# A change to a kernel

A Trainium2 kernel in raw Bass for eight cores. Each change is traced through the code before it is run; then its result is given, and at the end why.

## The inputs

From the reference program:

~~~python
D_MODEL = 1024
BATCH = 2
SEQ = 8192
DEPTH = 1
GRID_W = 64
CTX_LEN = 256
HEAD_DIM = 64
N_Q_HEADS = 8
N_KV_HEADS = 2
GQA_GROUP = N_Q_HEADS // N_KV_HEADS
WINDOW = 128
BLOCK = 128
ROPE_BASE = 10000.0
ROPE_PAIRS = HEAD_DIM // 4
N_GMLP_GROUPS = 8
GMLP_GROUP_DIM = 64
GMLP_WIDTH = N_GMLP_GROUPS * GMLP_GROUP_DIM
CHUNK = 128
FFN_HIDDEN = ((8 * D_MODEL // 3 + 255) // 256) * 256
Q_W = N_Q_HEADS * HEAD_DIM
KV_W = N_KV_HEADS * HEAD_DIM
IN_SPLITS = (Q_W, Q_W + KV_W, Q_W + 2 * KV_W, Q_W + 2 * KV_W + GMLP_WIDTH,
             Q_W + 2 * KV_W + 2 * GMLP_WIDTH, Q_W + 2 * KV_W + 2 * GMLP_WIDTH + D_MODEL)
IN_W = Q_W + 2 * KV_W + 2 * GMLP_WIDTH + 2 * D_MODEL
LN_EPS = 1e-5
NEG_INF = -1e30
DEEPNORM_ALPHA = (2 * DEPTH) ** 0.25
DEEPNORM_BETA = (8 * DEPTH) ** -0.25
kernel_name = 'hybrid_window_gqa_gmlp_dit_block'
def setup_inputs(seed: int = 0) -> dict:
    key = jax.random.key(seed)
    ks = jax.random.split(key, 21)
    f32 = jnp.float32
    def nrm(k, shape, s):
        return jax.random.normal(k, shape, f32) * s
    return {
        'x': nrm(ks[0], (BATCH, SEQ, D_MODEL), 1.0),
        'c': nrm(ks[1], (BATCH, D_MODEL), 1.0),
        'ctx': nrm(ks[2], (BATCH, CTX_LEN, D_MODEL), 1.0),
        'c_ctx': nrm(ks[3], (D_MODEL,), 1.0),
        'w_ada': nrm(ks[4], (DEPTH, D_MODEL, 6 * D_MODEL), 0.5 * D_MODEL ** -0.5),
        'b_ada': nrm(ks[5], (DEPTH, 6 * D_MODEL), 0.02),
        'w_in': nrm(ks[6], (DEPTH, D_MODEL, IN_W), D_MODEL ** -0.5),
        'attn_sink': nrm(ks[7], (DEPTH, N_Q_HEADS), 0.5),
        'gmlp_ln_g': 1.0 + nrm(ks[8], (DEPTH, GMLP_WIDTH), 0.02),
        'gmlp_ln_b': nrm(ks[9], (DEPTH, GMLP_WIDTH), 0.02),
        'w_spatial': nrm(ks[10], (DEPTH, N_GMLP_GROUPS, CHUNK, CHUNK), CHUNK ** -0.5),
        'b_spatial': 1.0 + nrm(ks[11], (DEPTH, N_GMLP_GROUPS, CHUNK), 0.02),
        'w_branch_a': nrm(ks[12], (DEPTH, Q_W, D_MODEL), Q_W ** -0.5),
        'w_branch_b': nrm(ks[13], (DEPTH, GMLP_WIDTH, D_MODEL), GMLP_WIDTH ** -0.5),
        'w_out': nrm(ks[14], (DEPTH, D_MODEL, D_MODEL), DEEPNORM_BETA * D_MODEL ** -0.5),
        'ln1_g': 1.0 + nrm(ks[15], (DEPTH, D_MODEL), 0.02),
        'ln1_b': nrm(ks[16], (DEPTH, D_MODEL), 0.02),
        'w_ffn_in': nrm(ks[17], (DEPTH, D_MODEL, 2 * FFN_HIDDEN), D_MODEL ** -0.5),
        'w_ffn_out': nrm(ks[18], (DEPTH, FFN_HIDDEN, D_MODEL), DEEPNORM_BETA * FFN_HIDDEN ** -0.5),
        'ln2_g': 1.0 + nrm(ks[19], (DEPTH, D_MODEL), 0.02),
        'ln2_b': nrm(ks[20], (DEPTH, D_MODEL), 0.02),
    }
~~~

## The kernel

This version passes the check below. Parts that the changes do not touch are left out, as marked.

~~~python
import numpy as np
from contextlib import ExitStack
import concourse.bass as bass
import concourse.mybir as mybir
from concourse.bass_utils import run_bass_kernel_spmd
F32 = mybir.dt.float32
BF16 = mybir.dt.bfloat16
AF = mybir.ActivationFunctionType
ALU = mybir.AluOpType
NCORES = 8
D = 1024
T = 2048
NT = 16
TH = 2304
NTH = 18
CTX = 256
FFH = 2816
NF = 22
FG = 2
NR = NF // FG
ALPHA = 2.0 ** 0.25
EPS = 1e-5
SEQ = 8192
KB = 1024
ARENA_BYTES = 207 * KB
CELL = 32
BANK = 2048
# ... lines 28 to 31 left out
    def __init__(self):
        self.calls = []
    def __getattr__(self, name):
        def f(*a, **kw):
            self.calls.append((name, a, kw))
            return self
        return f
class Graph:
    ENG = ('pe', 'act', 'dve', 'pool', 'sp')
    ENGINES = 16.0
    MARGIN = 2.0
    PEMARGIN = 0.2
    XMARGIN = 0.15
    def __init__(self):
        self.ops = []
        self.cells = {}
    @staticmethod
    def is_ap(x):
        return hasattr(x, 'ap') and hasattr(x, 'offset') and hasattr(x, 'tensor')
# ... lines 51 to 76 left out
    def free(ap):
        n = 1
        for s, k in list(ap.ap)[1:]:
            n *= int(k)
        return n
# ... lines 82 to 156 left out
        def dep(i, hard):
            if i is not None and i != o.id:
                deps[i] = deps.get(i, False) or hard
# ... lines 160 to 218 left out
        def nxt(e):
            t = free[e]
            while pend[e] and pend[e][0][0] <= t:
                r, p, i = heapq.heappop(pend[e])
                heapq.heappush(avail[e], (p, i))
            if avail[e]:
                return t
            if pend[e]:
                return pend[e][0][0]
            return None
        queues = {'sp': [], 'pool': []}
        now = [0.0]
        def release(i, t_dma):
            for s in ops[i].succ:
                q = ops[s]
                if q.deps[i] and t_dma is not None:
                    q.ready = max(q.ready, t_dma + (self.MARGIN if q.eng != 'sp' else 0.0))
                elif not q.deps[i] and t_dma is None:
                    q.ready = max(q.ready, free[ops[i].eng])
                else:
                    continue
                q.npred -= 1
                if q.npred == 0:
                    heapq.heappush(pend[q.eng], (q.ready, q.prio, q.id))
        def dma_next():
            heads = [q[0] for q in queues.values() if q]
            act = [h for h in heads if h[0] <= now[0] + 1e-9]
            ev = [h[0] for h in heads if h[0] > now[0] + 1e-9]
            if act:
                ev.append(now[0] + min(h[1] for h in act) * sum(h[3] for h in act) / self.ENGINES)
            return min(ev) if ev else None
# ... lines 250 to 302 left out
    def emit(self, nc, es):
# ... lines 304 to 323 left out
        for o in seq:
            e = o.eng
            w = []
            for d in sorted(o.deps, key=lambda d: -ops[d].pos):
                p = ops[d]
                if p.dma:
                    if not o.deps[d] or kdma[e] >> bits[p.id] & 1:
                        continue
                else:
                    if not o.deps[d] or know[e][p.eng] >= p.pos:
                        continue
                w.append(p)
                p.need = True
                for x in self.ENG:
                    know[e][x] = max(know[e][x], p.vc[x])
                kdma[e] |= p.vdma
            waits[o.id] = w
            o.vc = dict(know[e])
            o.vdma = kdma[e]
            if o.dma:
                bits[o.id] = ndma
                for k, last in enumerate(sem_last):
                    if last.eng == e and kdma[e] >> bits[last.id] & 1:
                        o.sem = k
                        o.semval = last.semval + 16
                        sem_last[k] = o
                        break
                else:
                    o.sem = len(sem_last)
                    o.semval = 16
                    sem_last.append(o)
                o.vdma |= 1 << ndma
                ndma += 1
            else:
                o.vc[e] = max(o.vc[e], o.pos)
        for e in self.ENG:
            n = 0
            for o in order[e]:
                if not o.dma and o.need:
                    n += 1
                    o.tick = n
        sems = {e: es.enter_context(nc.semaphore("s_" + e)) for e in self.ENG}
        dsems = [es.enter_context(nc.semaphore("d_%d" % k)) for k in range(len(sem_last))]
        block = es.enter_context(nc.Block())
        reg = {'pe': block.tensor, 'act': block.scalar, 'dve': block.vector, 'pool': block.gpsimd, 'sp': block.sync}
        last = {e: None for e in self.ENG}
        for e in self.ENG:
            def body(engine, items=order[e], e=e):
                for o in items:
                    for p in waits[o.id]:
                        if p.dma:
                            engine.wait_ge(dsems[p.sem], p.semval)
                        else:
                            engine.wait_ge(sems[p.eng], p.tick)
                    ins = o.fn(engine)
                    o.last = ins.ins.name
                    if o.dma:
                        ins.then_inc(dsems[o.sem], 16)
                    elif o.need:
                        ins.then_inc(sems[e], 1)
                if e == 'sp':
                    for o in self.finals:
                        engine.wait_ge(dsems[o.sem], o.semval)
            reg[e](body)
def build_nc(debug_stop=None):
    nc = bass.Bass("TRN2", target_bir_lowering=False)
    es = ExitStack()
    G = Graph()
    def din(name, shape):
        return nc.dram_tensor(name, list(shape), F32, kind="ExternalInput").ap()
    xh = din("xh", [TH, D])
    ctxb = din("ctxb", [CTX, D])
    cvec_d = din("cvec", [128, 16])
    wada_d = din("wada", [24, 128, 8 * 256])
    badac_d = din("badac", [128, 128])
    badag_d = din("badag", [128, 16])
    wqk_d = din("wqk", [5, 128, 8 * 128])
    wu_d = din("wu", [4, 128, 8 * 128])
    wv_d = din("wv", [128, 8 * 128])
    wvb_d = din("wvb", [128, 8 * 512])
    wc1_d = din("wc1", [8, 128, 24 * 128])
    wout_d = din("wout", [128, 8 * 1024])
    wst_d = din("wst", [128, 8 * 128])
    bsbc_d = din("bsbc", [128, 512])
    wff1_d = din("wff1", [NR, 128, FG, 8 * 256])
    wff2_d = din("wff2", [NR, 128, FG * 1024])
    ropec_d = din("ropec", [128, TH])
    ropes_d = din("ropes", [128, TH])
    masks_d = din("masks", [128, 4 * 128])
    ident_d = din("ident", [128, 128])
    perm_d = din("perm", [128, 128])
    esink_d = din("esink", [128, 8])
    glgc_d = din("glgc", [128, 8])
    ln1g_d = din("ln1g", [128, D])
    ln1b_d = din("ln1b", [128, D])
    ln2g_d = din("ln2g", [128, D])
    ln2b_d = din("ln2b", [128, D])
    out_d = nc.dram_tensor("out", [T, D], F32, kind="ExternalOutput").ap()
    gate_d = [nc.dram_tensor("gate%d" % i, [1, D], F32, kind="Internal").ap() for i in range(2)]
    arena = es.enter_context(nc.sbuf_tensor("arena", [128, ARENA_BYTES // 2], BF16))
    psum = es.enter_context(nc.psum_tensor("psum", [128, 4096], F32))
    def at(kib, dtype, *shape):
        off = int(kib * KB)
        esz = 4 if dtype == F32 else 2
        n = int(np.prod(shape))
        assert off % 32 == 0 and off + n * esz <= ARENA_BYTES, (off, n * esz)
        a = arena[:, off // 2: off // 2 + n * esz // 2]
        if dtype == F32:
            a = a.bitcast(F32)
        if len(shape) == 2:
            a = a.rearrange('p (a b) -> p a b', a=shape[0])
        elif len(shape) == 3:
            a = a.rearrange('p (a b c) -> p a b c', a=shape[0], b=shape[1])
        elif len(shape) == 4:
            a = a.rearrange('p (a b c d) -> p a b c d', a=shape[0], b=shape[1], c=shape[2])
        return a
    def bk(i, n=1):
        return psum[:, i * 512:(i + n) * 512]
    def bkb(i):
        return psum[:, i * 512:(i + 1) * 512].bitcast(BF16)
    def flat(a):
        return a.rearrange('p a b -> p (a b)') if len(a.shape) == 3 else a
    cst = [0]
    def const(dtype, *shape):
        esz = 4 if dtype == F32 else 2
        off = cst[0]
        cst[0] += (int(np.prod(shape)) * esz + 31) // 32 * 32
        return at(off / KB, dtype, *shape)
    ident = const(BF16, 128)
    perm = const(BF16, 128)
    masks = const(BF16, 4, 128)
    esink = const(F32, 8)
    esk = const(F32, 8)
    modc = const(F32, 4, 4, 8)
    badac = const(F32, 4, 4, 8)
    cvec = const(F32, 16)
    sc = const(BF16, 16)
    glgc = const(F32, 8)
    badag = at(206, F32, 2, 8)
    gcol = at(206.0625, F32, 2, 8)
    bias2 = const(F32, 4, 128)
    g2bc = const(F32, 1024)
    neghalf = const(F32, 8)
    NST = 12
    stt = const(F32, NST, 16)
    mvr = const(F32, NST, 8)
    dens = const(F32, 2, 2, 8)
    assert cst[0] <= 10 * KB, cst[0]
    hT = at(10, BF16, 8, TH)
    h2T = hT[:, :, 0:T]
    qT = yaT = at(46, BF16, 4, 4, 512)
    guT = ybT = at(62, BF16, 4, 4, 512)
    xmid = [at(78 + 4 * t, F32, D) for t in range(NT)]
    merged = [at(94, BF16, 8, 8, 128), at(126, BF16, 8, 8, 128)]
    kT = at(120, BF16, TH)
    kcT = at(124.5, BF16, CTX)
    vaug = at(125, BF16, NTH, 2, 66)
    vcaug = at(129.75, BF16, 2, 2, 66)
    vnp = [at(102, BF16, 8, 512), at(131, BF16, 8, 512)]
    wst = at(139, BF16, 8, 128)
    ones = at(141, BF16, 64)
    wada0 = [at(46 + 4 * i, BF16, 8, 256) for i in range(8)]
    xr = [at(x, F32, D) for x in (78, 82, 86, 90, 102, 106, 131, 135)]
    def xslot(n):
        return xr[n if n < 8 else n % 4]
    wada1 = [at(98, BF16, 8, 256), at(88, BF16, 8, 256)]
    xnb = [at(x, BF16, D) for x in (110, 112, 94, 96)]
    gvb = [at(114 + 2 * i, F32, 512) for i in range(3)]
    wqk = at(142, BF16, 5, 8, 128)
    wv = at(152, BF16, 8, 128)
    wu = at(154, BF16, 4, 8, 128)
    wvb = at(162, BF16, 8, 512)
    hcT = at(170, BF16, 8, CTX)
    ropec = at(174, F32, TH)
    ropes = at(183, F32, TH)
    qraw = [at(192 + i, BF16, 512) for i in range(2)]
    rt = [at(194 + 4 * i, F32, 2, 512) for i in range(2)]
    g1bc = at(202, F32, 1024)
    wada1b = [at(194, BF16, 8, 256), at(88, BF16, 8, 256)]
    PT = [at(78, BF16, 5, 8, 128), at(110, BF16, 5, 8, 128)]
    sbt = [at(166, F32, 512), at(172, F32, 512)]
    yatm = [at(168 + i, BF16, 512) for i in range(3)]
    wc1 = [at(x, BF16, 24, 128) for x in (154, 160, 142, 182, 188)]
    th = [at(150, F32, 2, 512), at(174, F32, 2, 512), at(178, F32, 2, 512)]
    woutb = at(182, BF16, 8, 1024)
    wstage = at(198, F32, 1024)
    xr2 = [at(46, F32, D), at(62, F32, D)]
    ln1g = at(50, F32, D)
    ln1b = at(66, F32, D)
    xnb2 = [at(166 + 2 * i, BF16, D) for i in range(2)]
    w1 = [at(x, BF16, FG, 8, 256) for x in (198, 142, 158)]
    w2 = [at(x, BF16, FG, 1024) for x in (54, 58, 70, 74, 46)]
    w2st = [at(170, F32, 512), at(180, F32, 512)]
    sgb = [at(172 + 2 * i, F32, 512) for i in range(2)]
    actb = [at(x, BF16, FG, 1024) for x in (176, 150, 154, 50, 62, 66)]
    y0 = [at(182 + 4 * i, F32, D) for i in range(2)]
    junk = at(190, F32, D)
    ln2b = at(166, F32, D)
    ln2g = at(194, F32, D)
    spq = []
    def load(dst, src, queued=False, **kw):
        if queued and spq:
            kw['order'] = spq[-1:]
        o = G.op('sp', lambda e: e.dma_start(out=dst, in_=src), **kw)
        if queued:
            spq.append(o)
        return o
    fifo = []
    def cast_load(dst, src, queued=False, **kw):
        if queued and fifo:
            kw['order'] = list(kw.get('order', ())) + fifo[-1:]
        o = G.op('pool', lambda e: e.dma_start(out=dst, in_=src, max_dma_last_dim=4096), **kw)
        if queued:
            fifo.append(o)
        return o
    def turn_dma(dst, src):
        return G.op('sp', lambda e: e.dma_start_transpose(out=dst, in_=src))
    def mm(out, pairs, part=4):
        n = len(pairs)
        for i0 in range(0, n, part):
            def f(e, i0=i0):
                for i in range(i0, min(i0 + part, n)):
                    r = e.matmul(out, lhsT=pairs[i][0], rhs=pairs[i][1], start=(i == 0), stop=(i == n - 1))
                return r
            o = G.op('pe', f)
        return o
    st_i = [0]
    def stats(src, n, both=False):
        s = st_i[0] % NST
        st_i[0] += 1
        st, mv = stt[:, s], mvr[:, s]
        for i in range(n // 512):
            G.op('dve', lambda e, i=i: e.bn_stats(out=st[:, 6 * i:6 * i + 6], in_=src[:, 512 * i:512 * i + 512]))
        G.op('dve', lambda e: e.bn_aggr(out=mv[:, 0:2], in_=st[:, 0:6 * (n // 512)]))
        G.op('dve', lambda e: e.tensor_scalar(out=mv[:, 2:3], in0=mv[:, 1:2], scalar1=EPS, scalar2=None, op0=ALU.add))
        G.op('dve', lambda e: e.tensor_scalar(out=mv[:, 5:6], in0=mv[:, 0:1], scalar1=-1.0, scalar2=None, op0=ALU.mult))
        G.op('pool', lambda e: e.tensor_tensor(out=mv[:, 3:4], in0=mv[:, 2:3], in1=neghalf[:, 0:1], op=ALU.pow))
        if both:
            G.op('pool', lambda e: e.tensor_scalar(out=mv[:, 4:5], in0=mv[:, 5:6], scalar1=mv[:, 3:4], scalar2=1.0,
                                                   op0=ALU.mult, op1=ALU.mult))
            return mv[:, 3:4], mv[:, 4:5]
        return mv[:, 3:4], mv[:, 5:6]
    class Banks:
        def __init__(self, *b):
            self.b, self.i = b, 0
        def __call__(self):
            self.i += 1
            return self.b[(self.i - 1) % len(self.b)]
    def col_block(h, w, bank):
        kind, q = {0: 0, 1: 1, 3: 2, 4: 3}[h // 4], h % 4
        pm = bk(bank)[:, 0:4]
        def f(e):
            for s in range(2):
                for k in range(8):
                    r = e.matmul(pm[:, 2 * s:2 * s + 2], lhsT=w[:, k, s * 128:(s + 1) * 128], rhs=sc[:, k:16:8],
                                 start=(k == 0), stop=(k == 7))
            return r
        G.op('pe', f, dur=16 * 0.055)
        dst, ba = modc[:, kind, q, 0:4], badac[:, kind, q, 0:4]
        if kind in (1, 3):
            G.op('dve', lambda e: e.scalar_tensor_tensor(out=dst, in0=pm, scalar=1.0, in1=ba, op0=ALU.add, op1=ALU.add))
        else:
            G.op('dve', lambda e: e.tensor_tensor(out=dst, in0=pm, in1=ba, op=ALU.add))
    def gate_block(h, w, bank):
        which, q = (0, h - 8) if h < 12 else (1, h - 20)
        pm = bk(bank)[:, 0:4]
        def f(e):
            for s in range(2):
                for k in range(8):
                    r = e.matmul(pm[:, 2 * s:2 * s + 2], lhsT=w[:, k, s * 128:(s + 1) * 128], rhs=sc[:, k:16:8],
                                 start=(k == 0), stop=(k == 7))
            return r
        G.op('pe', f, dur=16 * 0.055)
        col = gcol[:, which]
        G.op('dve', lambda e: e.tensor_tensor(out=col[:, 2 * q:2 * q + 2], in0=pm[:, 0:4:2],
                                              in1=badag[:, which, 2 * q:2 * q + 2], op=ALU.add))
        if q < 3:
            return
        if which == 0:
            G.op('dve', lambda e: e.tensor_scalar(out=col, in0=col, scalar1=0.5, scalar2=None, op0=ALU.mult))
        row = gate_d[which]
        load(row.rearrange('a (p c) -> (a p) c', c=8), col)
        load((g2bc if which else g1bc), row.to_broadcast([128, D]))
    def mcol(kind, chunk, which):
        i = (chunk % 2) * 2 + which
        return modc[:, kind, chunk // 2, i:i + 1]
    tiles = [('x', i) for i in range(NTH)] + [('c', i) for i in range(2)]
    def x_load(n, **kw):
        kind, ti = tiles[n]
        src = (ctxb if kind == 'c' else xh)[ti * 128:(ti + 1) * 128, :]
        if 4 <= n < 8:
            return cast_load(xslot(n), src, queued=True, **kw)
        return load(xslot(n), src, queued=True, **kw)
    nx = [0]
    def a1_norm(first, n):
        xs = []
        for i in range(n):
            src, dst = xslot(first + i), xnb[nx[0] % 4]
            nx[0] += 1
            rstd, mu = stats(src, 1024)
            G.op('pool', lambda e, src=src, dst=dst, rstd=rstd, mu=mu: e.tensor_scalar(
                out=dst, in0=src, scalar1=mu, scalar2=rstd, op0=ALU.add, op1=ALU.mult))
            xs.append(dst)
        return xs
    def a1_turn(xs, c, bank):
        n = len(xs)
        pt = bk(bank)[:, 0:128 * n]
        def f(e):
            for i in range(n):
                r = e.matmul(pt[:, i * 128:(i + 1) * 128], lhsT=xs[i][:, c * 128:(c + 1) * 128], rhs=ident,
                             start=True, stop=True)
            return r
        G.op('pe', f, dur=n * 0.058)
        return pt
    def a1_mod(first, n, c, pt, dve):
        kind, ti = tiles[first]
        which = 0 if kind == 'x' else 1
        dst = (hcT if which else hT)[:, c, ti * 128:ti * 128 + 128 * n]
        sc_, sh_ = mcol(1, c, which), mcol(0, c, which)
        if not dve:
            G.op('act', lambda e: e.activation(out=dst, in_=pt, func=AF.Identity, scale=sc_, bias=sh_))
        else:
            G.op('dve', lambda e: e.tensor_scalar(out=dst, in0=pt, scalar1=sc_, scalar2=sh_, op0=ALU.mult, op1=ALU.add))
    def a1(first, n, banks, split=False):
        xs = a1_norm(first, n)
        for c in range(8):
            a1_mod(first, n, c, a1_turn(xs, c, banks()), split and c % 2 == 1)
    qk_i = [0]
    def qk_unit(m, hcol, n, dst, banks, pbanks):
        pq = bk(banks())[:, 0:n]
        mm(pq, [(wqk[:, m, k, :], hT[:, k, hcol:hcol + n]) for k in range(8)])
        qk_turn(pq, hcol, n, dst, pbanks)
    def qk_turn(pq, hcol, n, dst, pbanks):
        ps = bk(pbanks())[:, 0:n]
        r = qk_i[0] % 2
        qk_i[0] += 1
        qr = qraw[r][:, 0:n]
        a, b_ = rt[r][:, 0, 0:n], rt[r][:, 1, 0:n]
        G.op('act', lambda e: e.activation(out=qr, in_=pq, func=AF.Copy))
        G.op('pe', lambda e: e.matmul(ps, lhsT=perm, rhs=qr, start=True, stop=True))
        G.op('dve', lambda e: e.tensor_tensor(out=a, in0=pq, in1=ropec[:, hcol:hcol + n], op=ALU.mult))
        G.op('dve', lambda e: e.tensor_tensor(out=b_, in0=ps, in1=ropes[:, hcol:hcol + n], op=ALU.mult))
        G.op('pool', lambda e: e.tensor_tensor(out=dst, in0=a, in1=b_, op=ALU.add))
    def k_unit(g, banks, pbanks=None):
        n = 512 if g < 4 else 256
        qk_unit(4, g * 512, n, kT[:, g * 512:g * 512 + n], banks, pbanks or banks)
    def q_unit(m, g, banks, pbanks=None):
        qk_unit(m, g * 512, 512, qT[:, g, m, :], banks, pbanks or banks)
    def v_unit(n, banks):
        kind, ti = tiles[n]
        src = hT if kind == 'x' else hcT
        dst = (vaug if kind == 'x' else vcaug)[:, ti, :, 0:64]
        pv = bk(banks())[:, 0:128]
        mm(pv, [(src[:, k, ti * 128:(ti + 1) * 128], wv[:, k, :]) for k in range(8)], 8)
        G.op('act', lambda e: e.activation(out=dst, in_=pv.rearrange('p (a b) -> p a b', a=2), func=AF.Copy))
    def kc_unit(banks):
        pq = bk(banks())[:, 0:CTX]
        mm(pq, [(wqk[:, 4, k, :], hcT[:, k, :]) for k in range(8)])
        G.op('act', lambda e: e.activation(out=kcT, in_=pq, func=AF.Copy))
    gelus = []
    def u_unit(m, g, banks):
        pq = bk(banks())
        mm(pq, [(wu[:, m, k, :], hT[:, k, g * 512:(g + 1) * 512]) for k in range(8)])
        u_gelu(pq, m, g)
    def u_gelu(pq, m, g):
        gelus.append(G.op('act', lambda e: e.activation(out=guT[:, g, m, :], in_=pq, func=AF.Gelu_apprx_tanh)))
    def vn(t):
        return vnp[t // 8][:, t % 8]
    def vb_unit(t, banks):
        pq = bk(banks())
        mm(pq, [(hT[:, k, t * 128:(t + 1) * 128], wvb[:, k, :]) for k in range(8)])
        gv = gvb[t % 3]
        gelus.append(G.op('act', lambda e: e.activation(out=gv, in_=pq, func=AF.Gelu_apprx_tanh)))
        rstd, mu = stats(gv, 512)
        G.op('pool', lambda e: e.tensor_scalar(out=vn(t), in0=gv, scalar1=mu, scalar2=rstd, op0=ALU.add, op1=ALU.mult))
    att_i = [0]
    bk_qk = Banks(0, 2)
    bk_misc = Banks(5)
    def att(j):
        g, tt = j // 4, slice((j % 4) * 128, (j % 4 + 1) * 128)
        P = PT[j % 2]
# ... lines 705 to 707 left out
        for s in (0, 2, 1, 3, 4):
            b0 = bk_qk()
            ks = srcs[s][0]
            def f(e, b0=b0, ks=ks):
                for kv in range(2):
                    i = e.matmul(bk(b0 + kv), lhsT=ks[kv * 64:(kv + 1) * 64, :], rhs=qT[kv * 64:(kv + 1) * 64, g, :, tt],
                                 start=True, stop=True)
                return i
# ... lines 716 to 718 left out
            if s in (0, 2):
                mi = (0 if j == 0 else 1) if s == 0 else (3 if j == NT - 1 else 2)
                G.op('dve', lambda e, s=s, mi=mi: e.tensor_tensor(
                    out=P[:, s], in0=P[:, s], in1=masks[:, mi:mi + 1, :].to_broadcast([128, 8, 128]), op=ALU.mult))
        pf = bk(bk_misc())
        def f(e):
            for c in range(4):
                for gi in range(2):
                    i = e.matmul(pf[gi * 64:(gi + 1) * 64, c * 128:(c + 1) * 128],
                                 lhsT=vn(j)[:, (2 * c + gi) * 64:(2 * c + gi + 1) * 64], rhs=wst[:, 2 * c + gi, :],
                                 start=True, stop=True)
            return i
# ... lines 731 to 741 left out
            def f(e, kv=kv):
                for h in range(4):
                    for s in range(5):
                        i = e.matmul(ob[:, h, 0:65], lhsT=P[:, s, kv * 4 + h, :], rhs=srcs[s][1][:, kv, 0:65],
                                     start=(s == 0), stop=(s == 4))
                return i
# ... lines 748 to 755 left out
        if j in (3,):
            pt = bkb(bk_misc())
            def f(e):
                for c in range(4):
                    i = e.transpose(pt[:, c * 128:(c + 1) * 128], ya[:, c * 128:(c + 1) * 128], ident)
                return i
# ... lines 762 to 767 left out
    def c1_slot(i):
        return wc1[i if i < 5 else (i - 5) % 3]
    def c1_load(i):
        cast_load(flat(c1_slot(i)), wc1_d[i % 8])
    def c1_unit(i, g, banks):
        w = c1_slot(i)
        m = i % 8
        t2 = th[c1_i[0] % 3]
        c1_i[0] += 1
        ht = slice(g * 512, (g + 1) * 512)
        for x in range(2):
            pg = bk(banks())
            mm(pg, [(w[:, 8 + 8 * x + k, :], hT[:, k, ht]) for k in range(8)])
            G.op('act', lambda e, x=x, pg=pg: e.activation(out=t2[:, x], in_=pg, func=AF.Tanh, scale=0.5))
        for x, y in enumerate((yaT, ybT)):
            pa = bk(banks())
            mm(pa, [(w[:, 4 * x + k, :], y[:, g, k, :]) for k in range(4)])
            G.op('dve', lambda e, x=x, pa=pa: e.scalar_tensor_tensor(out=t2[:, x], in0=t2[:, x], scalar=1.0, in1=pa,
                                                                     op0=ALU.add, op1=ALU.mult))
        dst = merged[g // 2][:, 4 * (g % 2):4 * (g % 2) + 4, m, :]
        G.op('pool', lambda e: e.tensor_tensor(
            out=dst, in0=t2[:, 0].rearrange('p (a b) -> p a b', a=4),
            in1=t2[:, 1].rearrange('p (a b) -> p a b', a=4), op=ALU.add))
    def wout_step(k):
        load(wstage, wout_d[:, k * 1024:(k + 1) * 1024])
        G.op('pool', lambda e: e.tensor_tensor(out=woutb[:, k, :], in0=wstage, in1=g1bc, op=ALU.mult))
# ... lines 794 to 816 left out
                                                               bias=mcol(2, c, 0)))
    def load_w1(i):
        for fi in range(FG):
            cast_load(flat(w1[i % 3][:, fi]), wff1_d[i % NR][:, fi])
    w2st_i = [0]
    def load_w2(i):
        for q in range(2 * FG):
            stg = w2st[w2st_i[0] % 2]
            w2st_i[0] += 1
            fi, hs = q // 2, slice((q % 2) * 512, (q % 2 + 1) * 512)
            load(stg, wff2_d[i % NR][:, q * 512:(q + 1) * 512])
            G.op('pool', lambda e, fi=fi, hs=hs, stg=stg: e.tensor_tensor(
                out=w2[i % 5][:, fi, hs], in0=stg, in1=g2bc[:, hs], op=ALU.mult))
    def ab(i):
        return actb[i % 3] if i < 6 else actb[i % 6]
    gu_i = [0]
    def gu(i, tg, fi, banks):
        sg = sgb[gu_i[0] % 2]
        gu_i[0] += 1
        w = w1[i % 3]
        tok = slice((tg % 2) * 512, (tg % 2 + 1) * 512)
        ps = []
        for x in range(2):
            ps.append(bk(banks()))
            mm(ps[x], [(w[:, fi, k, x * 128:(x + 1) * 128], h2T[:, k, tg * 512:(tg + 1) * 512])
                       for k in range(8)])
        G.op('act', lambda e: e.activation(out=sg, in_=ps[0], func=AF.Silu))
        G.op('dve', lambda e: e.tensor_tensor(out=ab(i)[:, fi, tok], in0=ps[1], in1=sg, op=ALU.mult))
    def dn(rounds, t, b0, last):
        tk = slice((t % 8) * 128, (t % 8 + 1) * 128)
        for half in range(2):
            mm(bk(b0 + half), [(ab(i)[:, fi, tk], w2[i % 5][:, fi, half * 512:(half + 1) * 512])
                               for i in rounds for fi in range(FG)])
        acc = xmid[t]
        if last:
            tail(t, b0)
        elif rounds[0] % NR == 0:
            G.op('dve', lambda e: e.scalar_tensor_tensor(out=acc, in0=acc, scalar=ALPHA, in1=bk(b0, 2), op0=ALU.mult,
                                                         op1=ALU.add))
        else:
            G.op('dve', lambda e: e.tensor_tensor(out=acc, in0=bk(b0, 2), in1=acc, op=ALU.add))
    G.finals = []
    held = []
    def tail(t, b0):
        acc = xmid[t]
        y = y0[t % 2]
        s = st_i[0] % NST
        st_i[0] += 1
        st, mv = stt[:, s], mvr[:, s]
        def half(h):
            return slice(h * 512, (h + 1) * 512)
        rs = dens[:, t % 2, 0, 0:1]
        if t == NT - 1:
            for h in range(2):
                G.op('dve', lambda e, h=h: e.tensor_tensor(out=bk(b0 + h), in0=bk(b0 + h), in1=acc[:, half(h)], op=ALU.add))
                G.op('dve', lambda e, h=h: e.bn_stats(out=st[:, 6 * h:6 * h + 6], in_=bk(b0 + h)))
            G.op('dve', lambda e: e.bn_aggr(out=mv[:, 0:2], in_=st[:, 0:12]))
            G.op('dve', lambda e: e.tensor_scalar(out=rs, in0=mv[:, 1:2], scalar1=EPS, scalar2=None, op0=ALU.add))
            G.op('pool', lambda e: e.tensor_tensor(out=rs, in0=rs, in1=neghalf[:, 0:1], op=ALU.pow))
            for h in range(2):
                G.op('dve', lambda e, h=h: e.scalar_tensor_tensor(
                    out=bk(b0 + h), in0=bk(b0 + h), scalar=mv[:, 0:1], in1=ln2g[:, half(h)], op0=ALU.subtract,
                    op1=ALU.mult))
            held[0]()
            for h in range(2):
                G.op('dve', lambda e, h=h: e.scalar_tensor_tensor(
                    out=acc[:, half(h)], in0=bk(b0 + h), scalar=rs, in1=ln2b[:, half(h)], op0=ALU.mult,
                    op1=ALU.add))
                G.finals.append(load(out_d[t * 128:(t + 1) * 128, half(h)], acc[:, half(h)]))
            return
        for h in range(2):
            G.op('dve', lambda e, h=h: e.scalar_tensor_tensor(
                out=bk(b0 + h), in0=bk(b0 + h), scalar=1.0, in1=acc[:, half(h)], op0=ALU.mult, op1=ALU.add,
                accum_out=st[:, h:h + 1]))
        G.op('dve', lambda e: e.tensor_scalar(out=mv[:, 0:1], in0=st[:, 0:1], scalar1=st[:, 1:2], scalar2=-1.0 / D,
                                              op0=ALU.add, op1=ALU.mult))
        G.op('act', lambda e: e.activation(out=junk, in_=bk(b0, 2), func=AF.Square, bias=mv[:, 0:1], scale=1.0,
                                           accum_out=st[:, 8:9]))
        yy = bk(b0, 2) if t == NT - 2 else y
        G.op('dve', lambda e: e.scalar_tensor_tensor(out=yy, in0=bk(b0, 2), scalar=mv[:, 0:1], in1=ln2g, op0=ALU.add,
                                                     op1=ALU.mult))
        G.op('dve', lambda e: e.tensor_scalar(out=rs, in0=st[:, 8:9], scalar1=1.0 / D, scalar2=EPS, op0=ALU.mult,
                                              op1=ALU.add))
        G.op('pool', lambda e: e.tensor_tensor(out=rs, in0=rs, in1=neghalf[:, 0:1], op=ALU.pow))
        def close():
            if t == NT - 2:
                G.op('dve', lambda e: e.scalar_tensor_tensor(out=acc, in0=yy, scalar=rs, in1=ln2b, op0=ALU.mult,
                                                             op1=ALU.add))
            else:
                G.op('act', lambda e: e.activation(out=acc, in_=y, func=AF.Copy, scale=rs))
                G.op('pool', lambda e: e.tensor_tensor(out=acc, in0=acc, in1=ln2b, op=ALU.add))
            G.finals.append(load(out_d[t * 128:(t + 1) * 128, :], acc))
        if t == NT - 2:
            held.append(close)
        else:
            close()
    load(cvec, cvec_d)
    load(flat(badac.rearrange('p a b c -> p a (b c)')), badac_d)
    for n in range(4):
        x_load(n)
    G.op('pool', lambda e: e.memset(neghalf, -0.5))
    G.op('act', lambda e: e.activation(out=sc, in_=cvec, func=AF.Silu))
    first = (0, 4, 1, 5, 2, 6, 3, 7)
    def first_load(i):
        return cast_load(flat(wada0[i]), wada_d[first[i]], queued=True)
    first_load(0)
    cast_load(ident, ident_d, queued=True)
    first_load(1)
    for q in range(4):
        if q:
            first_load(2 * q)
            l0 = first_load(2 * q + 1)
        if q < 2:
            for m in (2 * q, 2 * q + 1):
                cast_load(flat(wu[:, m]), wu_d[m], queued=True)
        elif q == 2:
            cast_load(flat(wqk[:, 4]), wqk_d[4], queued=True)
            cast_load(perm, perm_d, queued=True)
    def rope_load(a, b, after):
        load(ropec[:, a:b], ropec_d[:, a:b], queued=True, after=after)
        load(ropes[:, a:b], ropes_d[:, a:b], queued=True, after=after)
    def keep_warm(w, bank):
        po = bk(bank)
        def f(e):
            for i in range(4):
                r = e.matmul(po, lhsT=w[:, i, 0:128], rhs=flat(w)[:, 0:512], start=True, stop=True)
            return r
        G.op('pe', f, dur=4 * 0.216)
    xs = a1_norm(0, 4)
    for q in range(4):
        pts = [a1_turn(xs, c, 6 + c % 2) for c in (2 * q, 2 * q + 1)]
        for i in (2 * q, 2 * q + 1):
            col_block(first[i], wada0[i], 5)
            if 2 <= i <= 6:
                for _ in range(2):
                    keep_warm(wada0[i], 5)
        for c in (2 * q, 2 * q + 1):
            a1_mod(0, 4, c, pts[c % 2], c % 2 == 1)
        for m in range(5):
            def f(e, m=m, q=q):
                for k in (2 * q, 2 * q + 1):
                    w = wu[:, m, k, :] if m < 4 else wqk[:, 4, k, :]
                    r = e.matmul(bk(m), lhsT=w, rhs=hT[:, k, 0:512], start=(k == 0), stop=(k == 7))
                return r
            G.op('pe', f)
    rope_load(0, 512, [l0])
    x_load(4)
    x_load(5)
    x_load(6)
    x_load(7)
    lq = lx = cast_load(flat(wqk[:, 0]), wqk_d[0], queued=True)
    lq = lx = cast_load(flat(wqk[:, 1]), wqk_d[1], queued=True)
    lq = lx = cast_load(flat(wqk[:, 2]), wqk_d[2], queued=True)
    lq = lx = cast_load(flat(wqk[:, 3]), wqk_d[3], queued=True)
    lw = cast_load(flat(wv), wv_d, queued=True)
    lv = cast_load(flat(wvb), wvb_d, queued=True)
    rope_load(512, 1024, [lq])
    for n in range(8, 12):
        x_load(n, after=[lx])
    G.op('pool', lambda e: e.memset(vaug[:, :, :, 64:66], 1.0))
    G.op('pool', lambda e: e.memset(vcaug[:, :, :, 64:66], 1.0))
    G.op('pool', lambda e: e.memset(ones, 1.0))
    ada = [12, 13, 14, 15, 16, 17, 18, 19, 8, 9, 10, 11, 20, 21, 22, 23]
    ada_i, ada_n = [0], [0]
    def ada_slot(i):
        return (wada1 if i < 8 else wada1b)[i % 2]
    def ada_load():
        i = ada_n[0]
        ada_n[0] += 1
        if i < 16:
            cast_load(flat(ada_slot(i)), wada_d[ada[i]], order=[lw])
    def ada_step(bank):
        i = ada_i[0]
        ada_i[0] += 1
        if i < 16:
            (gate_block if ada[i] // 4 in (2, 5) else col_block)(ada[i], ada_slot(i), bank)
            ada_load()
    A2B = Banks(0, 1, 2, 3, 4)
    B67 = Banks(5, 6, 7)
    def qk(g):
        k_unit(g, A2B)
        for m in range(4):
            q_unit(m, g, A2B)
    for m in range(4):
        u_gelu(bk(m), m, 0)
    qk_turn(bk(4), 0, 512, kT[:, 0:512], Banks(5))
    for m in range(2):
        q_unit(m, 0, A2B)
    a1(4, 4, B67)
    for m in range(2, 4):
        q_unit(m, 0, A2B)
    for m in range(4):
        u_unit(m, 1, A2B)
    qk(1)
    cast_load(flat(wst), wst_d, queued=True)
    lw = cast_load(flat(masks), masks_d, queued=True)
    rope_load(1024, TH, [lw])
    load(esink, esink_d, after=[lw])
    load(glgc, glgc_d, after=[lw])
    load(flat(badag), badag_d, after=[lw])
    load(flat(bias2), bsbc_d, after=[lw])
    for t in range(8):
        vb_unit(t, A2B)
        v_unit(t, A2B)
        if t == 3:
            a1(8, 4, B67)
            for n in range(12, 16):
                x_load(n)
    for m in range(4):
        u_unit(m, 2, A2B)
    for t in range(8, 12):
        vb_unit(t, A2B)
    a1(12, 4, B67)
    for n in range(16, 20):
        x_load(n)
    ada_load()
    for m in range(4):
        u_unit(m, 3, A2B)
        if m == 0:
            a1(16, 2, B67)
        if m == 2:
            a1(18, 2, B67)
            ada_load()
        if m == 3:
            ada_step(A2B())
    for t in range(12, 16):
        vb_unit(t, A2B)
        if t - 12 < 3:
            q_unit(t - 12, 2, A2B)
        if t % 2:
            ada_step(A2B())
    kc_unit(A2B)
    v_unit(18, A2B)
    v_unit(19, A2B)
    k_unit(4, A2B)
    v_unit(16, A2B)
    pr = bk(A2B())
    def f(e):
        for g in range(8):
            i = e.matmul(pr[(g % 2) * 64:(g % 2 + 1) * 64, (g // 2) * 128:(g // 2 + 1) * 128], lhsT=ones, rhs=wst[:, g, :],
                         start=True, stop=True)
        return i
    G.op('pe', f)
    for c in range(4):
        G.op('dve', lambda e, c=c: e.scalar_tensor_tensor(
            out=bias2[:, c, :], in0=pr[:, c * 128:(c + 1) * 128], scalar=glgc[:, 4 + c:5 + c], in1=bias2[:, c, :],
            op0=ALU.mult, op1=ALU.add))
    G.op('act', lambda e: e.activation(out=esk, in_=esink, func=AF.Exp), after=gelus[-1:])
    B67 = Banks(6, 7)
    k_unit(2, B67, bk_misc)
    v_unit(8, B67)
    v_unit(9, B67)
    fill = [lambda m=m: q_unit(m, 2, B67, bk_misc) for m in range(3, 4)]
    fill += [lambda: k_unit(3, B67, bk_misc)]
    fill += [lambda m=m: q_unit(m, 3, B67, bk_misc) for m in range(4)]
    vs = [10, 11, 12, 13, 14, 15, 17]
    for j in range(4):
        att(j)
        ada_step(bk_misc())
        for q in range(2):
            if fill:
                fill.pop(0)()
            if vs:
                v_unit(vs.pop(0), B67)
    c1_load(0)
    c1_load(1)
    for f in fill:
        f()
    for i in range(2, 5):
        c1_load(i)
    c1 = [(m, 0) for m in range(4)]
    for m in range(8):
        c1 += [(m, 1)] + ([(m + 4, 0)] if m < 4 else [])
    wo = 0
    att(4)
    ada_step(bk_misc())
    att(5)
    ada_step(bk_misc())
    nj = 6
    for n, (m, g) in enumerate(c1):
        c1_unit(m, g, B67)
        if g == 1 and m < 3:
            c1_load(m + 5)
        if g == 1 and m >= 5:
            c1_load(m + 3)
        if g == 1 and m == 4:
            for k in range(8):
                wout_step(k)
        if nj < NT:
            att(nj)
            nj += 1
        if n % 2 == 0 or n == len(c1) - 1:
            ada_step(bk_misc())
    load(ln1g, ln1g_d)
    load(ln1b, ln1b_d)
    B34 = Banks(3, 4)
    B0126 = Banks(0, 1, 2, 6)
    for m in range(8):
        c2(m, B34)
        for g in range(2, 4):
            c1_unit(8 + m, g, B0126)
        if m + 3 < 8:
            c1_load(8 + m + 3)
        if m == 5:
            load_w1(0)
    B4 = Banks(4, 5)
    load_w1(1)
    load_w2(0)
    load_w1(2)
    load_w2(1)
    seq = []
    for half in range(2):
        base = half * NR
        sets = [(0, 1), (2, 3), (4, 5), (6, 7), (8, 9, 10)] if half == 0 else [(0, 1), (2, 3), (4, 5), (6, 7, 8, 9, 10)]
        seq.append((half, [tuple(base + r for r in s) for s in sets]))
    GUB = Banks(0, 1, 6)
    w1_next, w2_next = [3], [2]
    def gu_round(i):
        half = i // NR
        r = [lambda tg=tg, fi=fi: gu(i, tg, fi, GUB) for tg in (2 * half, 2 * half + 1) for fi in range(FG)]
        def last(f=r[-1]):
            f()
            if w1_next[0] < 2 * NR:
                load_w1(w1_next[0])
                w1_next[0] += 1
        r[-1] = last
        return r
    allsets = seq[0][1] + seq[1][1]
    todo = []
    for s in allsets:
        todo.append([u for i in s for u in gu_round(i)])
    todo[0] = [todo[0][k] for k in (0, 1, 4, 5, 2, 3, 6, 7)]
    late = [lambda t=t: c2(t, B4) for t in range(8, NT)]
    nu = [0]
    def tick():
        nu[0] += 1
        if nu[0] % 4 == 1 and late:
            late.pop(0)()
    for u in todo[0]:
        tick()
        u()
    dn_i = [0]
    last_dn = None
    for n, s in enumerate(allsets):
        half = s[0] // NR
        fill = list(todo[n + 1]) if n + 1 < len(todo) else []
        per = -(-len(fill) // 8)
        lastset = s[-1] % NR == NR - 1
        while w2_next[0] <= s[-1]:
            load_w2(w2_next[0])
            w2_next[0] += 1
        for q in range(8):
            t = 8 * half + q
            tick()
            if n == len(allsets) - 1:
                b0 = (2, 4, 0, 6)[q % 4]
            else:
                b0 = 2 if n < 2 or dn_i[0] % 2 == 0 else 4
            dn(s, t, b0, lastset)
            dn_i[0] += 1
            lo, hi = q * per, (q + 1) * per
            if n == len(allsets) - 2:
                lo, hi = q * 3 // 2, (q + 1) * 3 // 2 if q < 7 else len(fill)
            if n < 3 and q == 6:
                hi = lo
            elif n < 3 and q == 7:
                lo -= per
            for u in fill[lo:hi]:
                tick()
                u()
        nxt = allsets[n + 1] if n + 1 < len(allsets) else ()
        for i in nxt:
            if w2_next[0] <= i:
                load_w2(w2_next[0])
                w2_next[0] += 1
        if n == 1:
            load(ln2g, ln2g_d)
            load(ln2b, ln2b_d)
    G.emit(nc, es)
    es.close()
    nc._graph = G
    return nc
def _rope_tables(start):
    pos = np.concatenate([np.arange(start, start + T), np.arange(start - 128, start), np.arange(start + T, start + T + 128)])
    rows = (pos // 64).astype(np.float64)
    cols = (pos % 64).astype(np.float64)
    inv = 10000.0 ** (-np.arange(16, dtype=np.float64) / 16)
    C = np.zeros((64, TH), np.float64)
    Sg = np.zeros((64, TH), np.float64)
    for d in range(64):
        p_ = rows if d < 32 else cols
        dd = d % 32
        i = dd % 16
        ang = p_ * inv[i]
        C[d] = np.cos(ang)
        Sg[d] = -np.sin(ang) if dd < 16 else np.sin(ang)
    C = C.astype(np.float32)
    Sg = Sg.astype(np.float32)
    return np.concatenate([C, C], 0), np.concatenate([Sg, Sg], 0)
def _perm_matrix():
    P = np.zeros((128, 128), np.float32)
    for m in range(128):
        d = m % 64
        dd = d % 32
        partner = d + 16 if dd < 16 else d - 16
        P[(m // 64) * 64 + partner, m] = 1.0
    return P
def prep_inputs(inp):
    f = lambda a: np.ascontiguousarray(np.asarray(a, dtype=np.float32))
    x = f(inp['x']); c = f(inp['c']); ctx = f(inp['ctx']); c_ctx = f(inp['c_ctx'])
    w_ada = f(inp['w_ada'])[0]; b_ada = f(inp['b_ada'])[0]; w_in = f(inp['w_in'])[0]
    sink = f(inp['attn_sink'])[0]
    glg = f(inp['gmlp_ln_g'])[0]; glb = f(inp['gmlp_ln_b'])[0]
    w_s = f(inp['w_spatial'])[0]; b_s = f(inp['b_spatial'])[0]
    w_a = f(inp['w_branch_a'])[0]; w_b = f(inp['w_branch_b'])[0]; w_out = f(inp['w_out'])[0]
    ln1g = f(inp['ln1_g'])[0]; ln1b = f(inp['ln1_b'])[0]; ln2g = f(inp['ln2_g'])[0]; ln2b = f(inp['ln2_b'])[0]
    w_ffn_in = f(inp['w_ffn_in'])[0]; w_ffn_out = f(inp['w_ffn_out'])[0]
    def ktile(w):
        n = w.shape[1]
        return np.ascontiguousarray(w.reshape(8, 128, n).transpose(1, 0, 2)).reshape(128, 8 * n)
    cols = np.arange(6 * D)
    for off in (2 * D, 5 * D):
        cols[off:off + D] = off + np.arange(D).reshape(128, 8).T.reshape(-1)
    wada_t = np.ascontiguousarray(w_ada[:, cols].reshape(8, 128, 24, 256).transpose(2, 1, 0, 3)).reshape(24, 128, 2048)
    qcols = []
    for cc in range(4):
        qcols += list(range(cc * 64, cc * 64 + 64)) + list(range((4 + cc) * 64, (4 + cc) * 64 + 64))
    qkcols = qcols + list(range(512, 640))
    pieces = lambda w: np.ascontiguousarray(w.reshape(8, 128, -1, 128).transpose(2, 1, 0, 3)).reshape(-1, 128, 1024)
    wqk = pieces(w_in[:, qkcols])
    wu = pieces(w_in[:, 768:1280])
    wv = ktile(w_in[:, 640:768])
    wvb = ktile(w_in[:, 1280:1792])
    wga = w_in[:, 1792:2816]
    wgb = w_in[:, 2816:3840]
    wc1 = np.zeros((8, 128, 24, 128), np.float32)
    for m in range(8):
        cs = slice(m * 128, (m + 1) * 128)
        wc1[m, :, 0:4] = w_a[:, cs].reshape(4, 128, 128).transpose(1, 0, 2)
        wc1[m, :, 4:8] = w_b[:, cs].reshape(4, 128, 128).transpose(1, 0, 2)
        wc1[m, :, 8:16] = wga[:, cs].reshape(8, 128, 128).transpose(1, 0, 2)
        wc1[m, :, 16:24] = wgb[:, cs].reshape(8, 128, 128).transpose(1, 0, 2)
    wc1 = wc1.reshape(8, 128, 24 * 128)
# ... lines 1260 to 1316 left out
_NC_CACHE = {}
def kernel(**inputs):
    in_maps = prep_inputs(inputs)
    if 'nc' not in _NC_CACHE:
        _NC_CACHE['nc'] = build_nc(None)
    nc = _NC_CACHE['nc']
    res = run_bass_kernel_spmd(nc, in_maps, core_ids=list(range(NCORES)))
    out = np.zeros((2, SEQ, D), np.float32)
    for core in range(NCORES):
        b = core // 4
        seg = core % 4
        out[b, seg * T:(seg + 1) * T] = res.results[core]["out"]
    return out
~~~

## The check

Each version is built for the chip and then run in the instruction-level simulator with its race detector on. The run must end, and the outputs must be finite and agree with the reference within bounds. A version can fail by a data race, a semaphore race, a deadlock, NaN or inf, wrong values, a read of memory that it has not written, or a refusal by the build. The simulator fills memory that was never written with NaN and refuses most reads of bytes that still belong to an earlier tile. The race detector takes semaphore waits and drains, with what follows from them, as order. Queue order serves between TensorE's matmuls and transposes, except in the row-tile case below; on another engine it does not order a compute instruction's write after an earlier compute instruction's read, whatever the distance. It also counts as data races, when nothing orders them, two engines on one PSUM bank and 32-partition quadrant, reads included; two matmuls from different row tiles of one tiling mode into one bank and quadrant; and two Pool instructions in which different Q7 cores both read or both write the same 16 partitions, the cores being counted from each operand's start partition. A wait on an engine's compute instruction covers its earlier compute instructions. Most reads of SBUF or PSUM bytes last written under another tensor's name are refused, padding included.

## Change 1, to the kernel above

~~~diff
--- before.py
+++ after.py
@@ -486,7 +486,7 @@
     xr = [at(x, F32, D) for x in (78, 82, 86, 90, 102, 106, 131, 135)]
     def xslot(n):
         return xr[n if n < 8 else n % 4]
-    wada1 = [at(98, BF16, 8, 256), at(88, BF16, 8, 256)]
+    wada1 = [at(98, BF16, 8, 256), at(202, BF16, 8, 256), at(88, BF16, 8, 256), at(194, BF16, 8, 256)]
     xnb = [at(x, BF16, D) for x in (110, 112, 94, 96)]
     gvb = [at(114 + 2 * i, F32, 512) for i in range(3)]
     wqk = at(142, BF16, 5, 8, 128)
@@ -499,7 +499,6 @@
     qraw = [at(192 + i, BF16, 512) for i in range(2)]
     rt = [at(194 + 4 * i, F32, 2, 512) for i in range(2)]
     g1bc = at(202, F32, 1024)
-    wada1b = [at(194, BF16, 8, 256), at(88, BF16, 8, 256)]
     PT = [at(78, BF16, 5, 8, 128), at(110, BF16, 5, 8, 128)]
     sbt = [at(166, F32, 512), at(172, F32, 512)]
     yatm = [at(168 + i, BF16, 512) for i in range(3)]
@@ -979,7 +978,9 @@
     ada = [12, 13, 14, 15, 16, 17, 18, 19, 8, 9, 10, 11, 20, 21, 22, 23]
     ada_i, ada_n = [0], [0]
     def ada_slot(i):
-        return (wada1 if i < 8 else wada1b)[i % 2]
+        if i % 2:
+            return wada1[1 if i < 8 else 2]
+        return wada1[0 if i < 12 else 3]
     def ada_load():
         i = ada_n[0]
         ada_n[0] += 1
@@ -990,7 +991,8 @@
         ada_i[0] += 1
         if i < 16:
             (gate_block if ada[i] // 4 in (2, 5) else col_block)(ada[i], ada_slot(i), bank)
-            ada_load()
+            if ada_n[0] != 12:
+                ada_load()
     A2B = Banks(0, 1, 2, 3, 4)
     B67 = Banks(5, 6, 7)
     def qk(g):
@@ -1022,22 +1024,28 @@
             a1(8, 4, B67)
             for n in range(12, 16):
                 x_load(n)
+            ada_load()
+            ada_load()
+        if t in (5, 7):
+            ada_step(A2B())
     for m in range(4):
         u_unit(m, 2, A2B)
+        if m % 2:
+            ada_step(A2B())
     for t in range(8, 12):
         vb_unit(t, A2B)
+        if t % 2:
+            ada_step(A2B())
     a1(12, 4, B67)
     for n in range(16, 20):
         x_load(n)
-    ada_load()
     for m in range(4):
         u_unit(m, 3, A2B)
         if m == 0:
             a1(16, 2, B67)
         if m == 2:
             a1(18, 2, B67)
-            ada_load()
-        if m == 3:
+        if m % 2:
             ada_step(A2B())
     for t in range(12, 16):
         vb_unit(t, A2B)
@@ -1072,7 +1080,8 @@
     vs = [10, 11, 12, 13, 14, 15, 17]
     for j in range(4):
         att(j)
-        ada_step(bk_misc())
+        if j % 2:
+            ada_step(bk_misc())
         for q in range(2):
             if fill:
                 fill.pop(0)()
@@ -1082,6 +1091,8 @@
     c1_load(1)
     for f in fill:
         f()
+    ada_load()
+    ada_load()
     for i in range(2, 5):
         c1_load(i)
     c1 = [(m, 0) for m in range(4)]
@@ -1089,9 +1100,7 @@
         c1 += [(m, 1)] + ([(m + 4, 0)] if m < 4 else [])
     wo = 0
     att(4)
-    ada_step(bk_misc())
     att(5)
-    ada_step(bk_misc())
     nj = 6
     for n, (m, g) in enumerate(c1):
         c1_unit(m, g, B67)
~~~

### Trace

**Step 1, hunks in order.**
- `wada1` goes from two slots (98, 88 KiB) to four (98, 202, 88, 194). Each holds 8·256·2 = 4096 bytes.
- `wada1b` (194, 88) is deleted.
- `ada_slot`: odd i uses 202 for i<8, else 88. Even i uses 98 for i<12, else 194.
- `ada_step`: the following load is skipped while `ada_n[0] == 12`.
- First vb loop: two loads at t==3, and steps at t=5 and 7 on A2B banks (0 to 4).
- `u_unit(m,2)` loop: steps at m=1,3. vb 8..11: steps at t=9,11.
- The load before `u_unit(m,3)` and the one at m==2 are removed. Steps come at m=1,3.
- att 0..3: steps only at j=1,3, bank 5.
- After `fill`: two loads. The steps after att(4) and att(5) are removed.

**Step 2, names.** The printed uses of `wada1b` were its definition and `ada_slot`; both are gone. The slots are views of the single tensor `arena`, so no foreign tensor name arises. The highest new slot ends at 206 KiB, and `badag` begins at 206. The assertion in `at` allows 207 KiB, and 202·1024 is a multiple of 32. This closes.

**Step 3, load and step counts by hand.**
- t=3: loads 0→98, 1→202.
- t=5: step 0 reads 98, load 2→98. t=7: step 1 reads 202, load 3→202.
- u(·,2): m=1 step 2, load 4→98; m=3 step 3, load 5→202.
- t=9: step 4, load 6→98; t=11: step 5, load 7→202.
- u(·,3): m=1 step 6, load 8→98; m=3 step 7, load 9→88.
- t=13: step 8, load 10→98; t=15: step 9, load 11→88. `ada_n` is now 12.
- att j=1: step 10 reads 98, no load. j=3: step 11 reads 88, no load.
- After `fill`: loads 12→194, 13→88. `ada_n` is 14.
- c1 loop: n=0 step 12, load 14→194; n=2 step 13, load 15→88; n=4 step 14; n=6 step 15. Later steps fail `if i < 16`.

Could a step read a slot whose load is missing or overwritten? Every step i follows load i, and no load reuses a slot before its step. All sixteen blocks are loaded and consumed once.

**Step 4, slot 98..102.** `xnb` ends at 98 and `vnp[0]` begins at 102. `merged[0]` covers 94..110, and `c1_unit(·,0)` writes 94..102. The last use of 98 is step 10, at att j=1, before any `c1_unit`. Even indices from 12 take 194. The collision suspected for i=12 is closed by `0 if i < 12 else 3`.

**Step 5, slot 202..206.** The other tenant is `g1bc`. Its write, `load((g2bc if which else g1bc), row.to_broadcast([128, D]))`, happens when q==3 and which==0, that is h=11, i=11. The last read of 202 as weights is step 7. Does a later load destroy `g1bc`? Odd i≥8 goes to 88, so nothing printed writes 202 between step 11 and `wout_step`. `rt[1]` ends at 202 and `wstage` covers 198..202, so neither reaches it.

**Step 6, slot 88..92.** `xr[2]` is 86..90 and `xr[3]` is 90..94. Tiles 18 and 19 take those slots, and `a1(18, 2, B67)` at m==2 reads them. Load 9 comes at m==3, after `a1` in the code. `PT[0]` is 5·8·128·2 = 10 KiB, 78..88, which ends exactly at the slot. `xmid` tiles occupy these bytes, but the printed calls to `c2` come after the c1 loop, when step 15 is done.

**Step 7, slot 194..198.** `rt[0]` lies there, so every `qk_turn` must precede load 12. The `fill` list has 1+1+4 = 6 units, with two pops per j; it is empty after j=2. The loads stand after `for f in fill`, so no rotary unit follows. The next tenant is `woutb[:, 6:8]`, written by `wout_step(6)` and `(7)` at (m,g)=(4,1). The list `c1` has 16 entries: 0..3 are (0..3,0), then (0,1),(4,0),(1,1),(5,0),(2,1),(6,0),(3,1),(7,0),(4,1). Entry 12 is (4,1); step 14 is at n=4. `wc1[4]` is 188..194 and stops at the slot. This leaves no overlap in live data.

**Step 8, inputs of the gates.** Gate blocks now start at step 8. `badag` is loaded before the vb loop, and `gcol` columns are separate per `which`. `g1bc` is complete in code order by j=3, before `wout_step`. `g2bc` comes with step 15 at n=6, before `load_w2(0)`. The modulation kinds of h 12..19 are done by step 7, before `c2`. The `modc` fields that `a1` needs come from `first`, untouched.

**Step 9, PSUM.** Extra `A2B()` calls shift the rotation over banks 0..4. Does a unit lose its bank before it is read? `vb_unit`, `v_unit`, `u_unit` and `col_block` each place their reader right after their matmuls. In `qk_unit`, `pq` and `ps` are consecutive members of five, so they differ. `pr` is read by its four vector operations before A2B is used again. `col_block` runs k=0..7 to completion for s=0 before `start` for s=1, so, per the Trainium skill's PSUM page, a second opening that clears the bank's bits harms no unfinished sum. In attention, the step still takes bank 5 between calls of `att`.

**Step 10, ordering on the machine.** Program order must become waits. The cell tracking, `schedule` and part of `emit` are left out; no guess is made. The printed `emit` waits on each hard dependency not already known: `engine.wait_ge(dsems[p.sem], p.semval)` for a DMA, a tick for an engine. `know[e]` is raised only by waits, so a Pool DMA into 194 after Pool's own read of `rt[0]` also gets a wait. The Trainium skill's DMA page says that only the full increment shows that data landed; the code waits on multiples of 16. A DMA semaphore is reused only if `kdma[e] >> bits[last.id] & 1`, meaning its previous count was already observed. The new loads go through the same `cast_load`.

**Step 11, cycles.** `order=[lw]` names the masks load, created before the first `ada_load`. Each dependency therefore points backwards. The number of weight DMAs stays sixteen; a new schedule can alter the number of semaphores, but no printed line shows a limit crossed.

**Step 12, forecast.** No fault was found. The riskiest new access is the weight load into 202, which shares bytes with `g1bc`. It is closed by `wada1[1 if i < 8 else 2]` with `g1bc` written only at i=11. Next is load 12 over `rt[0]`, placed after `for f in fill`. The version is expected to pass; what remains is the changed schedule in unseen lines.

Verdict before the run: it passes the check (chance of passing: 91 in 100).

### Result

The version passed the check. It also gave the right result on a Trainium2 chip.

## Why change 1 passed

A near version produced NaN or inf:

~~~text
NonfiniteError: arena has 30 nan elements, 0.18310546875%
~~~

From that version to this one:

~~~diff
--- before.py
+++ after.py
@@ -992,5 +992,6 @@
         if i < 16:
             (gate_block if ada[i] // 4 in (2, 5) else col_block)(ada[i], ada_slot(i), bank)
-            ada_load()
+            if ada_n[0] != 12:
+                ada_load()
     A2B = Banks(0, 1, 2, 3, 4)
     B67 = Banks(5, 6, 7)
@@ -1091,4 +1092,6 @@
     for f in fill:
         f()
+    ada_load()
+    ada_load()
     for i in range(2, 5):
         c1_load(i)
~~~

The place most easily broken is 194 to 198 KiB, shared by `rt[0]` and, through `0 if i < 12 else 3`, by weight blocks 12 and 14. Here `if ada_n[0] != 12:` stops step 10 from loading block 12. The two `ada_load()` calls stand after `for f in fill`, when no `qk_turn` remains.

Without those lines step i loads block i+2, so step 10, at att j=1, puts block 12 into 194. The loops at j=1 and j=2 then run `q_unit` for m=0..3 of group 3. `qk_i[0] % 2` alternates, so two of the four write the whole of `rt[0]` over the weights. Step 12, a `gate_block`, then reads those fp32 products as BF16.

The message fits: 30 elements at 0.18310546875% is 30 of 16384, one 128 by 128 slice `w[:, k, s * 128:(s + 1) * 128]`. Half of its elements are low halves of fp32 words; about one such pattern in 256 has the exponent of NaN or inf, near 32 in 8192. The message names only `arena`, so the instruction is likely, not named. The rule comes from the code: a block must stay intact from its load to its step. Waits in program order do not help, because the overwrite is itself in program order.

The trace in hindsight. The forecast was right. Step 7 decided it: six `fill` units, two popped per j, empty after j=2, and loads 12 and 13 behind `for f in fill`. Step 3's count, with `ada_n` at 12 before steps 10 and 11, recounts correctly. Step 5 is incomplete where it calls `g1bc` the other tenant of 202 to 206 KiB: `w1[0]` covers 198 to 206 as well. This does no harm, since `load_w1(0)` comes after the `wout_step` calls that read `g1bc` and after all sixteen weight blocks are used. Step 12 ranked slot 202 as riskiest and 194 next; the near version broke at 194. Step 10 rested on left-out lines of `schedule`, `emit` and the cell tracking, and step 11 left the semaphore count open. The passing run settles both for the simulator, and the chip's right result agrees.

To carry over. When weight loads are moved earlier into a scratch slot that another routine still writes, list by hand every writer of that slot between each load and the step that reads it, including queued units such as `fill`.
